# A change to a kernel

A Trainium2 kernel in raw Bass. Each change is traced through the code before it is run; then its result is given, and at the end why.

## The inputs

From the reference program:

~~~python
D_MODEL = 2048
BATCH = 1
SEQ = 256
DEPTH = 1
DEC_BATCH = 8
DEC_SEQ = 4
PAST_LEN = 256
PAGE_SIZE = 128
GDN_HEADS = 8
GDN_DK = 128
GDN_DV = 128
GDN_CONV = 4
GDN_CHUNK = 64
GDN_QK_W = GDN_HEADS * GDN_DK
GDN_V_W = GDN_HEADS * GDN_DV
DSA_HEADS = 8
DSA_KV_HEADS = 2
DSA_HEAD_DIM = 128
IDX_HEADS = 8
IDX_DIM = 64
IDX_SCALE = IDX_HEADS ** -0.5 * IDX_DIM ** -0.5
DSA_TOPK = 256
Q_BLOCK = 128
ROPE_THETA = 500000.0
ROPE_FRACTION = 4
D_FF = 5632
FFN_CONV = 3
NORM_EPS = 1e-6
kernel_name = "hybrid_gdn_dsa_convffn_decode_step"
~~~

The reference program's inputs, by name, type and shape:

~~~text
x_prompt: float32 [1, 256, 2048]
x_sample: float32 [8, 4, 2048]
c_prompt: float32 [1, 2048]
c_sample: float32 [8, 2048]
cache_k: float32 [1, 20, 128, 2, 128]
cache_v: float32 [1, 20, 128, 2, 128]
cache_idx_k: float32 [1, 20, 128, 64]
page_table: int32 [8, 2]
state_gdn: float32 [1, 8, 8, 128, 128]
state_gdn_conv: float32 [1, 8, 3, 3072]
state_ffn_conv: float32 [1, 8, 2, 11264]
w_ada: float32 [1, 2048, 12288]
b_ada: float32 [1, 12288]
g_norm1: float32 [1, 2048]
w_in: float32 [1, 2048, 10328]
w_gdn_conv: float32 [1, 4, 3072]
a_log: float32 [1, 8]
dt_bias: float32 [1, 8]
g_gdn_norm: float32 [1, 128]
w_gdn_out: float32 [1, 1024, 2048]
w_dsa_out: float32 [1, 1024, 2048]
w_o: float32 [1, 2048, 2048]
g_norm2: float32 [1, 2048]
w_up: float32 [1, 2048, 11264]
w_ffn_conv: float32 [1, 3, 11264]
b_ffn_conv: float32 [1, 11264]
w_down: float32 [1, 5632, 2048]
g_final: float32 [2048]
~~~

## The kernel

This version passes the check below. Parts that the changes do not touch are left out, as marked.

~~~python
from contextlib import ExitStack
import numpy as np
import concourse.bass as bass
from concourse import mybir
P = 128
D_MODEL, SEQ, DB, TS = 2048, 256, 8, 4
PAGE, PAST, NPOOL = 128, 256, 20
H, DK, CONV = 8, 128, 4
QH, KV, HD = 8, 2, 128
IH, ID = 8, 64
D_FF, FCONV = 5632, 3
ROPE_THETA, EPS = 500000.0, 1e-6
NS = DB * TS
N = SEQ + NS
NC = 1 + DB
NCP = NC + NC % 2
KT = D_MODEL // P
KS, CT = 4, 2
SLOT = KS * CT * P
RAW, RAW_A = 8, 4
RING, RING_A = 4, 2
QKV_T, Z_T, DSA_T = 3 * H, H, 16
FT = D_FF // P
FC = 4
NCH = FT // FC
HB = 4
LV = 7
# ... lines 28 to 32 left out
HI_F = (FCONV - 1) * DB
# ... lines 34 to 36 left out
V_GF = V_G2 + KT
V_WC = V_GF + KT
V_WF = V_WC + CONV * QKV_T
V_BF = V_WF + FCONV * 2 * FT
V_GN = V_BF + 2 * FT
V_ALL = V_GN + 1
PHASES = [("ada1", 2 * KT // CT * (KT // KS)), ("small", KT // KS), ("qkv", QKV_T // CT * (KT // KS)), ("z", Z_T // CT * (KT // KS)),
          ("dsa", DSA_T // CT * (KT // KS)), ("ada2", 4 * KT // CT * (KT // KS)),
          ("out", (KT // CT) * (2 * (KT // KS) + 2 * (H // KS))), ("wo", KT // CT * (KT // KS)),
          ("ffn", NCH * 2 * FC // CT * (KT // KS) + (NCH - 1) * KT // CT), ("last", KT // CT)]
BASE = {}
_b = 0
for _n, _c in PHASES:
# ... lines 50 to 55 stand in the diff
    c["ident"] = np.eye(P, dtype=f)
    c["ones"] = np.ones((P, P), f)
    j, i = np.meshgrid(np.arange(P), np.arange(P), indexing="ij")
    c["incl"] = (i >= j).astype(f)
    c["lev"] = np.stack([((i >> (l + 1)) == (j >> (l + 1))) & (((i >> l) & 1) == 1) & (((j >> l) & 1) == 0)
                         for l in range(LV)], 1).astype(f)
    js, is_ = np.meshgrid(np.arange(NS), np.arange(NS), indexing="ij")
    same = (js % DB) == (is_ % DB)
    tj, ti = js // DB, is_ // DB
    s = np.zeros((P, 4, NS), f)
# ... lines 66 to 77 left out
    for n, d in enumerate((HD, ID)):
        rot = d // 4
        half = rot // 2
# ... lines 81 to 108 left out
def decoder_step(nc, A, O):
    f32, f32r, i32 = mybir.dt.float32, mybir.dt.float32r, mybir.dt.int32
    ALU, ACT, AX = mybir.AluOpType, mybir.ActivationFunctionType, mybir.AxisListType
    ds = bass.ds
    ctx = ExitStack()
    with ctx:
        base0 = ((nc.sbuf_base + 31) // 32) * 32
        class Place:
            def __init__(self, at):
                self.at = at
            def take(self, name, shape, dt=f32):
                size = 4 * int(np.prod(shape[1:]))
                t = nc.alloc_sbuf_tensor_at(name, shape, dt, offset=self.at)
                self.at += (size + 31) // 32 * 32
                return t
# ... lines 124 to 137 left out
        vec = fixed.take("vec", [P, V_ALL])
        ada = fixed.take("ada", [P, 6 * KT, NC])
# ... lines 140 to 153 left out
        raw = [raw_a[:, r, :, :] for r in range(RAW_A)] + [raw_b[:, r, :, :] for r in range(RAW - RAW_A)]
# ... lines 155 to 157 left out
        pl = Place(rest_at)
# ... lines 159 to 202 left out
        gq = Place(tail_at)
# ... lines 204 to 241 left out
        dt_ = Place(tail_at)
# ... lines 243 to 261 left out
        assert du.at <= dsa_at + DSA_T * N * 4
        p_t = dt_.take("p_t", [P, 3, P])
        pn = dt_.take("pn", [NS, NS])
        pn_t = dt_.take("pn_t", [P, NS])
        o_n = dt_.take("o_n", [P, 2, P])
        o_ns = dt_.take("o_ns", [NS, P])
        rot_t = dt_.take("rot_t", [P, N])
        mp = Place(qkv_at + 2 * 4 * QH * N)
        mix = mp.take("mix_hi", [P, KT, N], f32r)
        mix_lo = mp.take("mix_lo", [P, KT, N], f32r)
# ... lines 272 to 287 stand in the diff
            return ctx.enter_context(nc.semaphore(name))
        raw_in = [sem(f"raw_in{i}") for i in range(RAW)]
        raw_free = [sem(f"raw_free{i}") for i in range(RAW)]
        hi_ready = sem("hi_ready")
        lo_ready, lo_dve = sem("lo_ready"), sem("lo_dve")
        ring_free = sem("ring_free")
        cond_cp = sem("cond_cp")
        cond_done = sem("cond_done")
        grp_free = [sem(f"grp_free{i}") for i in range(4)]
        c_in = sem("c_in")
        const_in, x_in, x_back, out_done = sem("const_in"), sem("x_in"), sem("x_back"), sem("out_done")
        c_ready = sem("c_ready")
        sq_ready, sq_used, ssq_ready, rs_ready = sem("sq_ready"), sem("sq_used"), sem("ssq_ready"), sem("rs_ready")
        h_t, h_hi_ready, h_lo_ready = sem("h_t"), sem("h_hi_ready"), sem("h_lo_ready")
        conv_y, conv_used = sem("conv_y"), sem("conv_used")
        small_done = sem("small_done")
        row_dve, row_act, row_tr = sem("row_dve"), sem("row_act"), sem("row_tr")
        G = {n: sem("gdn_" + n) for n in (
            "sq ssq rowm bc nrm br qk gram kt e d t1 t1t x xs dt t kss ra rt rs u us kend qkd sa S1 ks ssm rb sb o "
            "sin spout ssout dve").split()}
        X = {n: sem("dsa_" + n) for n in (
# ... lines 309 to 322 stand in the diff
        def grp(name, sets, g, i=0, per=0):
            return g % sets, gbase[name][g % sets] + g // sets + i * (per // sets)
        stretches, uses = [], [0] * RAW
        for first, end, size in ((0, BASE["ada2"], RAW), (BASE["ada2"], BASE["out"], RAW_A), (BASE["out"], NSLOTS, RAW)):
            stretches.append((first, end, size, list(uses)))
            for s_ in range(end - first):
                uses[s_ % size] += 1
        def raw_at(name, j, i=0, per=0):
            s_ = BASE[name] + j
            first, _, size, before = next(t for t in stretches if t[0] <= s_ < t[1])
            return (s_ - first) % size, before[(s_ - first) % size] + (s_ - first) // size + i * (per // size)
# ... lines 334 to 345 stand in the diff
            eng.wait_ge(raw_free[r], use + 2)
        GA, XA = 3, 1
        assert (GA * H + XA * QH) * CT == 4 * KT
        def split_at(name, j, i=0, per=0):
            s_ = BASE[name] + j
            return s_ % (RING_A if BASE["ada2"] <= s_ < BASE["out"] else RING), s_ + i * per
        LO_DVE = BASE["small"] // 2
        block = ctx.enter_context(nc.Block())
        @block.sync
        def _(sp):
            def load(r, use, slot):
# ... lines 357 to 362 stand in the diff
                    for r in range(size):
                        if r == RAW_A:
# ... lines 365 to 376 stand in the diff
                sp.dma_start(O["y"][:, k0 * N:k1 * N], x[:, k0:k1, :].rearrange("p k n -> p (k n)")).then_inc(out_done, 16)
            sp.wait_ge(out_done, 16 * (7 + 4))
            sp.wait_ge(G["spout"], 16 * (H + 1))
            sp.wait_ge(G["ssout"], 16 * (H + 1))
        @block.gpsimd
        def _(pool):
            for r in range(RAW):
                pool.sem_inc(raw_free[r], 1)
            pool.sem_inc(ring_free, RING)
            pool.sem_inc(sq_used, 2)
            pool.sem_inc(h_lo_ready, HB)
            def lo(name, j, i=0, per=0):
                r, _ = raw_at(name, j, i, per)
                q, cnt = split_at(name, j, i, per)
                pool.wait_ge(hi_ready, cnt + 1)
                nc.gpsimd.tensor_tensor(rest[r], raw[r], w_hi[q].bitcast(f32), ALU.subtract).then_inc(lo_ready, 1)
            def h_rest(base):
                with pool.Fori(0, KT // HB) as i:
                    for s_ in range(HB):
                        pool.wait_ge(h_hi_ready, i * HB + base + s_ + 1)
                        k = i * HB + s_
                        nc.gpsimd.tensor_tensor(h_lo[:, ds(k, 1), :].rearrange("p k n -> p (k n)"), hf[:, s_, :],
                                                h_hi[:, ds(k, 1), :].rearrange("p k n -> p (k n)").bitcast(f32),
                                                ALU.subtract).then_inc(h_lo_ready, 1)
# ... lines 401 to 405 left out
            nc.gpsimd.tensor_tensor(cact[:, :, 1, :], c_f[:, :, :], cact[:, :, 0, :].bitcast(f32), ALU.subtract).then_inc(c_ready, 1)
# ... lines 407 to 422 left out
        def _(act):
            A_ = nc.scalar.activation
            act.sem_inc(conv_used, 2)
            for g_ in range(4):
                act.sem_inc(grp_free[g_], 1)
            act.dma_start(c_f[:, :, :].rearrange("p k n -> p (k n)"), A["c"]).then_inc(c_in, 16)
            act.dma_start(consts[:, :], A["consts"]).then_inc(const_in, 16)
            act.dma_start(vec[:, :], A["vec"]).then_inc(const_in, 16)
            act.dma_start(heads_v[:, :], A["heads_v"]).then_inc(const_in, 16)
            act.dma_start(x[:, :, :].rearrange("p k n -> p (k n)"), A["x"]).then_inc(x_in, 16)
            act.dma_start(ptab[:, :], A["ptab"]).then_inc(X["load"], 16)
            def hi(name, j, i=0, per=0):
                r, use = raw_at(name, j, i, per)
                q, cnt = split_at(name, j, i, per)
                act.wait_ge(raw_in[r], use * 16 + 16)
                act.wait_ge(ring_free, cnt + 1 + (RING - RING_A if name == "ada2" else 0))
                A_(w_hi[q], raw[r], ACT.Copy).then_inc(hi_ready, 1)
# ... lines 440 to 442 left out
            A_(cact[:, :, 0, :], c_f[:, :, :], ACT.Copy).then_inc(c_ready, 1)
            def squares_of(n, i, s_, tile_done=None, before=0):
                if tile_done is not None:
                    act.wait_ge(tile_done, i * 2 + (before + s_ + 1))
                act.wait_ge(sq_used, i * 2 + n * KT + s_ + 1)
                A_(sq[:, s_, :], x[:, ds(i * 2 + s_, 1), :].rearrange("p k n -> p (k n)"),
                   ACT.Square).then_inc(sq_ready, 1)
            def rms(n):
# ... lines 451 to 455 left out
                A_(rsb[:, :], rsb[:, :], ACT.Exp, scale=-0.5).then_inc(rs_ready, 1)
            def h_round(base):
                with act.Fori(0, KT // HB) as i:
                    for s_ in range(HB):
                        act.wait_ge(h_t, i * HB + base + s_ + 1)
                        A_(h_hi[:, ds(i * HB + s_, 1), :].rearrange("p k n -> p (k n)"), hf[:, s_, :],
                           ACT.Copy).then_inc(h_hi_ready, 1)
# ... lines 463 to 468 left out
            act.wait_ge(const_in, 48)
# ... lines 470 to 474 left out
            act.dma_start(cst[:, :, 0:HI_S], A["gdn_hist"].rearrange("p (t n) -> p t n", t=QKV_T)).then_inc(const_in, 16)
            LA = 4
            def silu_tiles(g, i=0, per=0):
                for c in range(CT):
                    n = g * CT + c
                    t = i * (per * CT) + n
                    act.wait_ge(conv_y, t + 1)
# ... lines 482 to 508 left out
            def z_tiles(g, i=0, per=0):
                bs, _ = grp("z", 2, g)
# ... lines 511 to 540 left out
            def norms(n, m):
# ... lines 542 to 549 left out
                for c in range(3):
                    last = A_(br[:, c, :], bank[4 + c][:, 0:N], ACT.Copy)
# ... lines 552 to 555 left out
            with act.Fori(0, H) as h:
# ... lines 557 to 561 left out
                for l in range(1, LV):
# ... lines 563 to 565 left out
                    A_(x_p[:, :, :].rearrange("p c n -> p (c n)"), bank[4][:, 0:2 * P], ACT.Copy).then_inc(G["xs"], 1)
                    hi("ada2", l + 2, h, 4 * GA)
                for c in range(2):
# ... lines 569 to 571 left out
                    A_(r_p[:, :], bank[6][:, 0:P], ACT.Copy).then_inc(G["rs"], 1)
# ... lines 573 to 575 left out
                    A_(u_p[:, :], bank[6][:, 0:P], ACT.Copy).then_inc(G["us"], 1)
                    hi("ada2", LV + 2 + c, h, 4 * GA)
                act.wait_ge(G["o"], h + 1)
                act.dma_start(O["state_p"][ds(h, 1), :, :].rearrange("h p n -> (h p) n"), st_p[:, :]).then_inc(G["spout"], 16)
# ... lines 580 to 592 left out
            def gather(b, g):
                pid = act.value_load(ptab[0:1, 2 * b + g:2 * b + g + 1], min_val=0, max_val=NPOOL - 1)
                u = ID * (b % 2)
                act.dma_start(ik_c[u:u + ID, b // 2, PAGE * g:PAGE * (g + 1)],
                              A["cik"][ds(pid, 1), :, :].rearrange("s p n -> (s p) n")).then_inc(X["load"], 16)
                act.dma_start(kt_c[:, b, :, PAGE * g:PAGE * (g + 1)],
                              A["ck"][ds(pid, 1), :, :].rearrange("s p (k n) -> (s p) k n", k=KV)).then_inc(X["load"], 16)
                act.dma_start(v_c[:, b, g, :],
                              A["cv"][ds(pid, 1), :, :].rearrange("s p n -> (s p) n")).then_inc(X["load"], 16)
# ... lines 602 to 604 left out
            act.dma_start(O["k"], dsa[:, QH:QH + KV, :].rearrange("p k n -> p (k n)")).then_inc(out_done, 16)
            act.dma_start(O["v"], dsa[:, QH + KV:QH + 2 * KV, :].rearrange("p k n -> p (k n)")).then_inc(out_done, 16)
            act.dma_start(O["ik"], ikk[0:ID, :]).then_inc(out_done, 16)
# ... lines 608 to 612 left out
            A_(vtok_s[0:NS, :], bank[5][0:NS, 0:KV * HD], ACT.Copy).then_inc(X["vtd"], 1)
            for n in range(3 * IH):
                act.wait_ge(X["idx"], n + 1)
# ... lines 616 to 624 left out
            def sparse_head(h, last):
                j0 = 4 * GA * H
# ... lines 627 to 634 left out
                A_(p_t[:, :, :].rearrange("p c n -> p (c n)"), bank[5][:, 0:3 * P], ACT.Copy).then_inc(X["pts"], 1)
# ... lines 636 to 641 left out
            def gate_tiles(which, i, g0):
                bs, _ = grp("out", 4, 4 * g0 + which)
                wait_group(act, "out", 4 * g0 + which, i, 8)
                act.wait_ge(mix_done, i * 2 + g0 + 1)
                for c in range(CT):
                    last = A_(sg[:, which, c, :], bank[2 * bs + c][:, 0:N], ACT.Sigmoid)
                last.then_inc(g_sig, 1)
                act.wait_ge(g_sig, (i * 2 + g0) * 2 + which + 1)
                act.sem_inc(grp_free[bs], 1)
            act.wait_ge(out_done, 16 * 5)
            act.wait_ge(X["end"], QH)
            for j in range(LA):
                hi("out", j)
            def out_body(i, hold=0):
                for g0 in range(2):
                    for j in range(4):
                        hi("out", LA + 12 * g0 + j, i, 24)
                    gate_tiles(0, i, g0)
                    for j in range(4, 8):
                        hi("out", LA + 12 * g0 + j, i, 24)
                    gate_tiles(1, i, g0)
                    for j in range(8, 12):
                        hi("out", LA + 12 * g0 + j, i, 24)
            with act.Fori(0, 4) as i:
                out_body(i)
# ... lines 667 to 672 stand in the diff
                    for s_ in range(2):
                        squares_of(1, (j - 11) // 4, s_, x_done)
            for g in range(6, KT // 2):
                for s_ in range(2):
                    squares_of(1, g, s_, x_done)
# ... lines 678 to 718 stand in the diff
            V = nc.vector
            T_, S_, STT, CP = V.tensor_tensor, V.tensor_scalar, V.scalar_tensor_tensor, V.tensor_copy
            row = lambda a: a.rearrange("p k n -> p (k n)")
            def cond_copy(name, g, sets, i=0, per=0):
                wait_group(dve, name, g, i, per)
                CP(cond_t[:, :], bank[2 * (g % sets)][0:2 * NCP, 0:CT * P]).then_inc(cond_cp, 1)
            def cond_bias(name, g, sets, i=0, per=0):
                n0 = g + (2 * KT // CT if name == "ada2" else 0)
                dve.wait_ge(cond_done, i * per + (n0 + 1))
                t = i * (per * CT) + n0 * CT
                T_(ada[:, ds(t, CT), :], bank[2 * (g % sets) + 1][:, 0:CT * NCP].rearrange("p (c n) -> p c n", c=CT)[:, :, 0:NC],
                   vec[:, ds(t + V_BADA, CT)].unsqueeze(2).to_broadcast([P, CT, NC]), ALU.add).then_inc(grp_free[g % sets], 1)
            dve.sem_inc(mix_done, 1)
            def ada1_pair(first, i=0):
                for g in (first, first + 1):
                    for j in (4 * g + 1, 4 * g + 3):
                        r, _ = raw_at("ada1", j, i, 8)
                        q, n = split_at("ada1", j, i, 8)
                        dve.wait_ge(hi_ready, n + 1)
                        T_(rest[r], raw[r], w_hi[q].bitcast(f32), ALU.subtract).then_inc(lo_dve, 1)
# ... lines 739 to 741 left out
                    if g == 0:
                        dve.wait_ge(const_in, 48)
# ... lines 744 to 751 left out
            def scale_shift(n, sub):
# ... lines 753 to 757 left out
                with dve.Fori(0, KT // HB) as i:
# ... lines 759 to 770 left out
                    for s_ in range(HB):
                        k = i * HB + s_
                        sh = row(ada[:, ds(k + 3 * sub * KT, 1), :])
                        T_(hf[:, s_, SEQ:].rearrange("p (t b) -> p t b", b=DB), ht[:, s_, SEQ:].rearrange("p (t b) -> p t b", b=DB),
                           sh[:, 1:NC].unsqueeze(1).to_broadcast([P, TS, DB]), ALU.add).then_inc(h_t, 1)
# ... lines 776 to 779 left out
            dve.wait_ge(const_in, 64)
            def conv(psum, c, src, y, st, tile, tap0, taps, hist, ntile, keep):
                CP(src[:, c, taps - 1:taps - 1 + SEQ], psum[:, 0:SEQ])
                CP(row(st[:, ds(tile, 1), hist:hist + NS]), psum[:, SEQ:N])
                dve.drain()
                for w_ in range(taps):
                    wc = vec[:, ds(tile + (tap0 + w_ * ntile), 1)]
                    sp_ = src[:, c, w_:w_ + SEQ]
                    ss_ = row(st[:, ds(tile, 1), DB * w_:DB * w_ + NS])
                    if w_ == 0:
                        S_(y[:, c, 0:SEQ], sp_, wc, None, ALU.mult)
                        S_(y[:, c, SEQ:], ss_, wc, None, ALU.mult)
                        CP(row(keep[:, ds(tile, 1), :]), src[:, c, SEQ:SEQ + taps - 1])
                    else:
                        STT(y[:, c, 0:SEQ], sp_, wc, y[:, c, 0:SEQ], ALU.mult, ALU.add)
                        last = STT(y[:, c, SEQ:], ss_, wc, y[:, c, SEQ:], ALU.mult, ALU.add)
                    if w_ < taps - 1:
                        dve.drain()
                return last
            bs, _ = grp("small", 1, 0)
# ... lines 800 to 805 left out
            dve.sem_inc(grp_free[bs], 1)
            dve.sem_inc(small_done, 1)
            with dve.Fori(0, 6) as i:
                for g in range(2):
                    bs, _ = grp("qkv", 2, g)
                    wait_group(dve, "qkv", g, i, 2)
                    for c in range(CT):
                        t = i * 4 + 2 * g + c
                        dve.wait_ge(conv_used, t + 1)
                        conv(bank[2 * bs + c], c, cin, cy, cst, t, V_WC, CONV, HI_S, QKV_T, cpt).then_inc(conv_y, 1)
                    dve.drain()
                    dve.sem_inc(grp_free[bs], 1)
# ... lines 818 to 838 left out
            with dve.Fori(0, 4) as i:
                for g in range(2):
                    bs, _ = grp("dsa", 2, g)
                    wait_group(dve, "dsa", g, i, 2)
                    for c in range(CT):
                        last = CP(row(dsa[:, ds(i * 4 + 2 * g + c, 1), :]), bank[2 * bs + c][:, 0:N])
# ... lines 845 to 861 left out
            with dve.Fori(0, H) as h:
# ... lines 863 to 899 left out
                for l in range(1, LV):
# ... lines 901 to 928 left out
                    w_ = 4 if l < LV - 1 else 2
# ... lines 930 to 998 left out
            def accumulate(n):
                dve.wait_ge(X["rel"], n + 1)
                h_ = n % IH
                if n < 2 * IH:
                    out_, in_, w_ = sc_p[:, n // IH, :], rel[:, n % 2, 0:SEQ], iw_t[:, n // IH, h_:h_ + 1]
                else:
                    out_, in_, w_ = sc_s[:, :], rel[0:NS, n % 2, :], iw_s[:, h_:h_ + 1]
# ... lines 1006 to 1011 left out
            sets = [(sc_p[:, 0, :], wk_p[:, 0, :], top8[:, 0, :]), (sc_p[:, 1, :], wk_p[:, 1, :], top8[:, 1, :]),
# ... lines 1013 to 1041 left out
            s_, w_, t8 = sets[2]
# ... lines 1043 to 1072 left out
            with dve.Fori(0, QH) as h:
# ... lines 1074 to 1112 left out
                dve.sem_inc(X["end"], 1)
            dve.wait_ge(out_done, 16 * 5)
            with dve.Fori(0, 4) as i:
                for g0 in range(2):
                    for which in range(2):
                        bs, _ = grp("out", 4, 4 * g0 + 2 + which)
# ... lines 1119 to 1122 left out
                        dve.drain()
                        dve.sem_inc(grp_free[bs], 1)
                    for c in range(CT):
                        T_(mt[:, c, :], mt[:, c, :], sg[:, 1, c, :], ALU.add)
                    dve.drain()
                    for c in range(CT):
                        CP(row(mix[:, ds(i * 4 + 2 * g0 + c, 1), :]), mt[:, c, :])
                    dve.drain()
                    for c in range(CT):
                        k = i * 4 + 2 * g0 + c
# ... lines 1133 to 1206 stand in the diff
                    k = i * 2 + s_
                    xt = row(x[:, ds(k, 1), :])
                    last = STT(xt, xt, vec[:, ds(k + V_GF, 1)], rsb[:, :], ALU.mult, ALU.mult)
                dve.drain()
                dve.sem_inc(y_ready, 1)
        @block.tensor
        def _(pe):
            MM = nc.tensor.matmul
            row = lambda a: a.rearrange("p k n -> p (k n)")
            def tr(out, in_, n):
                return nc.tensor.transpose(out, in_, ident[0:n, 0:n])
            def wait_rest(name, j, i, per):
                _, cnt = split_at(name, j, i, per)
# ... lines 1220 to 1225 left out
            def cond(name, g, sets, s_, i=0, per=0):
                j = 4 * g + s_
                if s_ == 0:
                    n0 = g + (2 * KT // CT if name == "ada2" else 0)
                    pe.wait_ge(cond_cp, i * per + (n0 + 3 - sets))
                r, _ = raw_at(name, j, i, 4 * per)
# ... lines 1232 to 1238 left out
                for k in range(KS):
                    last = MM(out[0:NCP, 0:CT * P], cact[:, s_ * KS + k, 0, :], rest[r][:, k, :],
                              start=False, stop=(s_ * KS + k == KT - 1))
                    if k == 0:
                        last.then_inc(ring_free, 1)
                last.then_inc(raw_free[r], 1)
            def turn(name, g, sets, i=0, per=0):
                n0 = g + (2 * KT // CT if name == "ada2" else 0)
                bs, cnt = grp(name, sets, g, i, per)
                pe.wait_ge(cond_cp, i * per + (n0 + 3))
                pe.wait_ge(grp_free[bs], cnt + 1)
                for c in range(CT):
                    last = MM(bank[2 * bs + 1][:, c * NCP:(c + 1) * NCP], cond_t[:, c * P:(c + 1) * P],
                              cv["fold"][0:2 * NCP, :], start=True, stop=True)
                last.then_inc(cond_done, 1)
            def slot(name, j, hi_of, lo_of, banks, first, last_, i=0, per=0):
                r, _ = raw_at(name, j, i, per)
                q, cnt = split_at(name, j, i, per)
                pe.wait_ge(hi_ready, cnt + 1)
                for k in range(KS):
                    for c in range(CT):
                        w_ = w_hi[q][:, k, c * P:(c + 1) * P]
                        MM(banks[c][:, 0:N], w_, hi_of(k), start=(first and k == 0), stop=False)
                        ins = MM(banks[c][:, 0:N], w_, lo_of(k), start=False, stop=False)
                wait_rest(name, j, i, per)
                for k in range(KS):
                    for c in range(CT):
                        ins = MM(banks[c][:, 0:N], rest[r][:, k, c * P:(c + 1) * P], hi_of(k),
                                 start=False, stop=(last_ and k == KS - 1))
# ... lines 1268 to 1274 stand in the diff
                for s_ in range(nslots):
# ... lines 1276 to 1281 stand in the diff
            def norm_part(n, s_, i=0):
                pe.wait_ge(sq_ready, 2 * i + (n * KT + s_ + 1))
                MM(bank[7][:, 0:N], ones, sq[:, s_ % 2, :], start=(s_ == 0), stop=(s_ == KT - 1)).then_inc(sq_used, 1)
            def norm_end(n):
                pe.wait_ge(sq_used, (n + 1) * KT + 2)
                pe.sem_inc(ssq_ready, 1)
            pe.wait_ge(c_ready, 2)
            def ada1_pair(first, i=0):
                for g in (first, first + 1):
                    for s_ in range(KT // KS):
# ... lines 1292 to 1294 left out
                    if g == 0:
                        pe.wait_ge(const_in, 48)
# ... lines 1297 to 1314 left out
            for g in (DSA_T // CT - 2, DSA_T // CT - 1):
                bs, cnt = grp("dsa", 2, g)
                pe.wait_ge(grp_free[bs], cnt + 2)
            for m, bk in ((0, 2), (3, 3)):
                for c in range(3):
                    w_ = P if c < 2 else NS
# ... lines 1321 to 1423 left out
            for c in range(3):
                w_ = P if c < 2 else NS
# ... lines 1426 to 1428 left out
            for n in range(3 * IH):
# ... lines 1430 to 1441 left out
                ins.then_inc(X["idx"], 1)
            pe.wait_ge(X["rel"], 3 * IH)
            MM(bank[2][:, 0:N], rotm[:, 0, :], dsa[:, 0, :], start=True, stop=True).then_inc(X["rotq"], 1)
            with pe.Fori(0, QH) as h:
# ... lines 1446 to 1455 left out
                MM(bank[2][:, 0:N], rotm[:, 0, :], row(dsa[:, ds((h + 1) & (QH - 1), 1), :]), start=True, stop=True).then_inc(X["rotq"], 1)
# ... lines 1457 to 1484 left out
            pe.wait_ge(X["end"], QH)
            oh, ol = (lambda k: og_hi[:, k, :]), (lambda k: og_lo[:, k, :])
            dh, dl = (lambda k: do_hi[:, k, :]), (lambda k: do_lo[:, k, :])
            with pe.Fori(0, 4) as i:
                for g0 in range(2):
                    j = 12 * g0
                    group("out", 4, 4 * g0, j, 4, hh, hl, i, 8, 24)
                    group("out", 4, 4 * g0 + 1, j + 4, 4, hh, hl, i, 8, 24)
                    group("out", 4, 4 * g0 + 2, j + 8, 2, oh, ol, i, 8, 24)
                    group("out", 4, 4 * g0 + 3, j + 10, 2, dh, dl, i, 8, 24)
            pe.wait_ge(mix_done, KT // CT + 1)
            mh, ml = (lambda k: mix[:, k, :]), (lambda k: mix_lo[:, k, :])
            for g in range(KT // CT):
                group("wo", 3, g, 4 * g, 4, mh, ml)
                for s_ in range(CT * g - CT, CT * g):
                    if s_ >= 0:
                        norm_part(1, s_)
# ... lines 1502 to 1528 stand in the diff
    k, c = w.shape
    a = w.reshape(k // (KS * P), KS, P, c // (CT * P), CT * P)
    return a.transpose(3, 0, 2, 1, 4).reshape(c // (CT * P), k // (KS * P), P, SLOT)
def feature_major(a):
    t, f = a.shape
    return np.ascontiguousarray(a.reshape(t, f // P, P).transpose(2, 1, 0))
def columns(v):
    return v.reshape(-1, P).T
def kernel(**inputs):
    import concourse.bacc as bacc
    from concourse.bass_utils import run_bass_kernel_spmd
    I = {k: np.asarray(v) for k, v in inputs.items()}
# ... lines 1541 to 1548 left out
    half = 2 * KT // CT
# ... lines 1550 to 1556 left out
    up, dn = slots_of(I["w_up"][0], None), slots_of(I["w_down"][0], None)
# ... lines 1558 to 1563 left out
    stream = np.concatenate([parts[n] for n, _ in PHASES])
# ... lines 1565 to 1567 left out
    A = {
# ... lines 1569 to 1619 left out
~~~

## The check

Each version is built for the chip and then run in the instruction-level simulator with its race detector on. The run must end, and the outputs must be finite and agree with the reference within bounds. A version can fail by a data race, a semaphore race, a deadlock, NaN or inf, wrong values, a read of memory that it has not written, or a refusal by the build. The simulator fills memory that was never written with NaN and refuses most reads of bytes that still belong to an earlier tile.

## Change 1, to the kernel above

~~~diff
--- before.py
+++ after.py
@@ -50,6 +50,26 @@
     BASE[_n] = _b
     _b += _c
 NSLOTS = _b
+SUPERS = ((0, 4), (4, 4), (8, 3))
+_b = BASE["ffn"]
+for _n, (_c, _k) in enumerate(SUPERS):
+    BASE[f"up{_n}"] = _b
+    _b += _k * 2 * FC // CT * (KT // KS)
+    BASE[f"dn{_n}"] = _b
+    _b += _k * (KT // CT)
+assert _b == NSLOTS
+def ffn_slots():
+    per, up_of = 4 * (KT // KS) + KT // CT, (0, KT // KS, 2 * (KT // KS) + KT // CT, 3 * (KT // KS) + KT // CT)
+    out = []
+    for first, count in SUPERS:
+        for c in range(first, first + count):
+            for q in range(4):
+                at = BASE["ffn"] + (q * (KT // KS) if c == 0 else per * c - KT // CT + up_of[q])
+                out += [at + k for k in range(KT // KS)]
+        for m in range(KT // CT):
+            for c in range(first, first + count):
+                out.append(BASE["last"] + m if c == NCH - 1 else BASE["ffn"] + per * c + 3 * KT // CT + m)
+    return out
 def constants():
     f = np.float32
     c = {}
@@ -272,16 +292,16 @@
         sg = mp.take("sg", [P, 2, CT, N])
         mt = mp.take("mt", [P, CT, N])
         fp = Place(np_.at)
-        act_f = fp.take("act_f", [P, CT, N])
-        act_hi = fp.take("act_hi", [P, 2, FC, N], f32r)
-        act_lo = fp.take("act_lo", [P, 2, FC, N], f32r)
-        fst = fp.take("fst", [P, 2 * FT, HI_F + NS])
+        act_hi = fp.take("act_hi", [P, 4 * FC, N], f32r)
+        act_lo = fp.take("act_lo", [P, 4 * FC, N], f32r)
+        y_g = fp.take("y_g", [P, CT, N])
+        y_v = fp.take("y_v", [P, CT, N])
+        ftl = fp.take("ftl", [P, 2 * FT, HI_F])
         fpt = fp.take("fpt", [P, 2 * FT, FCONV - 1])
-        fin = fp.take("fin", [P, CT, FCONV - 1 + SEQ])
-        fy = fp.take("fy", [P, CT, N])
-        fsil = fp.take("fsil", [P, CT, N])
-        dtmp = fp.take("dtmp", [P, NS])
-        for q_ in (pl, gq, dt_, mp, fp):
+        fh = Place(max(fp.at, mp.at))
+        hcx = fh.take("hcx", [P, 2 * FT, NS])
+        htmp = fh.take("htmp", [P, 2 * FT, DB])
+        for q_ in (pl, gq, dt_, mp, fp, fh):
             assert q_.at <= nc.sbuf_usable_end, (q_.at, nc.sbuf_usable_end)
         bank = [ctx.enter_context(nc.psum_tensor(f"bank{i}", [P, 512], f32)) for i in range(8)]
         def sem(name):
@@ -309,14 +329,16 @@
             "load rot rotd clr sw vt vtd idx rel acc newk topk q rotq s m p pn pt ptm pts o on ot end outd ikn").split()}
         g_sig, mix_done = sem("g_sig"), sem("mix_done")
         x_done = sem("x_done")
-        sil_done, act_ready, down_done = sem("sil_done"), sem("act_ready"), sem("down_done")
+        tap_done, tap_used, y_done, sil_done = sem("tap_done"), sem("tap_used"), sem("y_done"), sem("sil_done")
+        act_done, act_hi_done, act_ready, down_done = sem("act_done"), sem("act_hi_done"), sem("act_ready"), sem("down_done")
+        hist_in, hist_z = sem("hist_in"), sem("hist_z")
         y_ready = sem("y_ready")
         used = [0] * 4
         gbase = {}
         for name, groups, sets in (("ada1", 2 * KT // CT, 2), ("small", 1, 1), ("qkv", QKV_T // CT, 2), ("z", Z_T // CT, 2),
                                    ("dsa", DSA_T // CT, 2), ("ada2", 4 * KT // CT, 1),
                                    ("out", 4 * (KT // CT), 4), ("wo", KT // CT, 3),
-                                   ("ffn", NCH * 2 * FC // CT + (NCH - 1) * KT // CT, 4), ("last", KT // CT, 3)):
+                                   ("up0", 16, 2), ("dn0", 8, 2), ("up1", 16, 2), ("dn1", 8, 2), ("up2", 12, 2), ("dn2", 8, 2)):
             gbase[name] = list(used)
             for s_ in range(sets):
                 used[s_] += (groups - s_ + sets - 1) // sets
@@ -334,12 +356,9 @@
         def wait_group(eng, name, g, i=0, per=0):
             if name == "out":
                 j, per_j = 12 * (g // 4) + (3, 7, 9, 11)[g % 4], 3 * per
-            elif name == "ffn":
-                n, m = divmod(g - 4, 12)
-                j = 4 * g + 3 if g < 4 else 16 + 24 * n + (3, 7, 8, 9, 10, 11, 12, 13, 14, 15, 19, 23)[m]
-                per_j = 2 * per
-            elif name == "last":
-                j, per_j = g, per
+            elif name[:2] == "dn":
+                k = SUPERS[int(name[2])][1]
+                j, per_j = k * g + k - 1, k * per
             else:
                 j, per_j = 4 * g + 3, 4 * per
             r, use = raw_at(name, j, i, per_j)
@@ -357,6 +376,9 @@
                 sp.wait_ge(raw_free[r], use + 1)
                 sp.dma_start(raw[r].rearrange("p k c -> p (k c)"),
                              A["stream"][ds(slot, 1), :, :].rearrange("s p n -> (s p) n")).then_inc(raw_in[r], 16)
+            def load_one(r, use, at):
+                sp.wait_ge(raw_free[r], use + 1)
+                sp.dma_start(raw[r].rearrange("p k c -> p (k c)"), A["stream"][at, :, :]).then_inc(raw_in[r], 16)
             for n, (first, end, size, before) in enumerate(stretches):
                 peel = 0
                 if n == 2:
@@ -365,12 +387,16 @@
                             sp.wait_ge(X["end"], QH)
                         load(r, before[r], first + r)
                     peel = 1
+                    end = BASE["ffn"]
                 loops = (end - first) // size
                 with sp.Fori(peel, loops) as i:
                     for r in range(size):
                         load(r, i + before[r], i * size + (first + r))
                 for r in range(end - first - loops * size):
                     load(r, before[r] + loops, first + loops * size + r)
+            for j, at in enumerate(ffn_slots()):
+                r, use = raw_at("ffn", j)
+                load_one(r, use, at)
             for part in range(4):
                 k0, k1 = part * KT // 4, (part + 1) * KT // 4
                 sp.wait_ge(y_ready, k1 // 2)
@@ -667,6 +693,8 @@
             bs, _ = grp("out", 4, 4 * (KT // CT) - 1)
             wait_group(act, "out", 4 * (KT // CT) - 1)
             act.dma_start(x[:, :, :].rearrange("p k n -> p (k n)"), A["x"]).then_inc(x_back, 16)
+            act.wait_ge(hist_z, 1)
+            act.dma_start(hcx[:, :, 0:HI_F], A["ffn_hist"].rearrange("p (t n) -> p t n", t=2 * FT)).then_inc(hist_in, 16)
             for j in range(LA, 32):
                 hi("wo", j)
                 if j >= 11 and j % 4 == 3:
@@ -678,41 +706,62 @@
             rms(1)
             for j in range(LA):
                 hi("ffn", j)
-            act.dma_start(fst[:, :, 0:HI_F], A["ffn_hist"].rearrange("p (t n) -> p t n", t=2 * FT)).then_inc(const_in, 16)
             h_round(KT)
-            def ffn_silu(c0, i):
-                for c in range(CT):
-                    t = i * FC + c0 + c
-                    act.wait_ge(conv_y, QKV_T + i * FC + c0 + c + 1)
-                    A_(fsil[:, c, :], fy[:, c, :], ACT.Silu,
-                       bias=vec[:, ds(t + V_BF, 1)]).then_inc(sil_done, 1)
-            for j in range(4):
-                hi("ffn", LA + j)
-            ffn_silu(0, 0)
-            for j in range(4, 12):
-                hi("ffn", LA + j)
-            ffn_silu(2, 0)
-            for j in range(12, 16):
-                hi("ffn", LA + j)
-            with act.Fori(0, NCH - 1) as i:
-                for j in range(4):
-                    hi("ffn", 16 + LA + j, i, 24)
-                ffn_silu(0, i + 1)
-                for j in range(4, 20):
-                    hi("ffn", 16 + LA + j, i, 24)
-                ffn_silu(2, i + 1)
-                for j in range(20, 24):
-                    hi("ffn", 16 + LA + j, i, 24)
-            for j in range(LA, KT // CT):
-                hi("last", j)
-                if j >= 5:
-                    for s_ in range(2):
-                        squares_of(2, j - 5, s_, down_done, (NCH - 1) * KT)
-            for g in range(3, KT // 2):
-                for s_ in range(2):
-                    squares_of(2, g, s_, down_done, (NCH - 1) * KT)
-            act.dma_start(O["ffn_tail_s"].rearrange("p (t n) -> p t n", t=2 * FT), fst[:, :, NS:]).then_inc(out_done, 16)
+            AC = ACT.Copy
+            def taps(name, g, y, t, i=0, per=0):
+                bs, _ = grp(name, 2, g)
+                wait_group(act, name, g, i, per)
+                for c in range(CT):
+                    A_(y[:, c, 0:SEQ], bank[2 * bs + c][:, 0:SEQ], AC, scale=vec[:, ds(t + (c + V_WF + (FCONV - 1) * 2 * FT), 1)])
+                for c in range(CT):
+                    A_(fpt[:, ds(t + c, 1), :].rearrange("p k n -> p (k n)"), bank[2 * bs + c][:, SEQ - FCONV + 1:SEQ], AC)
+                    last = A_(ftl[:, ds(t + c, 1), :].rearrange("p k n -> p (k n)"), bank[2 * bs + c][:, N - HI_F:N], AC)
+                last.then_inc(tap_done, 1)
+            def silu_pair(p, t):
+                act.wait_ge(y_done, p + 1)
+                act.wait_ge(act_done, p + 1)
+                for c in range(CT):
+                    last = A_(bank[4 + c][:, 0:N], y_g[:, c, :], ACT.Silu, bias=vec[:, ds(t + (c + V_BF), 1)])
+                last.then_inc(sil_done, 1)
+            def act_round(p, at):
+                act.wait_ge(act_done, p + 2)
+                for c in range(CT):
+                    last = A_(act_hi[:, ds(at + c, 1), :].rearrange("p k n -> p (k n)"), bank[6 + c][:, 0:N], AC)
+                last.then_inc(act_hi_done, 1)
+            for j in range(LA, 8):
+                hi("ffn", j)
+            for n, (first, count) in enumerate(SUPERS):
+                up = f"up{n}"
+                with act.Fori(0, count) as i:
+                    for half in range(2):
+                        g, j = 2 * half, 8 + 8 * half
+                        p, t = i * 2 + (2 * first + half), i * FC + (FC * first + CT * half)
+                        taps(up, g, y_g, t, i, 4)
+                        hi(up, j, i, 16)
+                        hi(up, j + 1, i, 16)
+                        silu_pair(p, t)
+                        hi(up, j + 2, i, 16)
+                        hi(up, j + 3, i, 16)
+                        taps(up, g + 1, y_v, t + FT, i, 4)
+                        hi(up, j + 4, i, 16)
+                        hi(up, j + 5, i, 16)
+                        act_round(p, i * FC + CT * half)
+                        hi(up, j + 6, i, 16)
+                        hi(up, j + 7, i, 16)
+                if n < len(SUPERS) - 1:
+                    with act.Fori(0, count) as i:
+                        for j in range(8, 16):
+                            hi(f"dn{n}", j, i, 8)
+            act.wait_ge(tap_done, 4 * NCH)
+            act.dma_start(O["ffn_tail_s"], ftl[:, :, :].rearrange("p t n -> p (t n)")).then_inc(out_done, 16)
             act.dma_start(O["ffn_tail_p"], fpt[:, :, :].rearrange("p t n -> p (t n)")).then_inc(out_done, 16)
+            k = SUPERS[-1][1]
+            for m in range(KT // CT):
+                for j in range(8 + k * m, min(8 + k * m + k, k * KT // CT)):
+                    hi("dn2", j)
+                act.wait_ge(down_done, (len(SUPERS) - 1) * (KT // CT) + m + 1)
+                for s_ in range(CT):
+                    squares_of(2, m, s_)
             rms(2)
         @block.vector
         def _(dve):
@@ -1133,74 +1182,90 @@
                         T_(row(mix_lo[:, ds(k, 1), :]), mt[:, c, :], row(mix[:, ds(k, 1), :]).bitcast(f32), ALU.subtract)
                     dve.drain()
                     dve.sem_inc(mix_done, 1)
-            def residual(psum, t, gate_tile, tmp):
-                xt, gt = row(x[:, ds(t, 1), :]), row(ada[:, ds(gate_tile, 1), :])
-                STT(xt[:, 0:SEQ], psum[:, 0:SEQ], gt[:, 0:1], xt[:, 0:SEQ], ALU.mult, ALU.add)
-                T_(tmp.rearrange("p (t b) -> p t b", b=DB), psum[:, SEQ:N].rearrange("p (t b) -> p t b", b=DB),
-                   gt[:, 1:NC].unsqueeze(1).to_broadcast([P, TS, DB]), ALU.mult)
-                dve.drain()
-                return T_(xt[:, SEQ:], xt[:, SEQ:], tmp, ALU.add)
+            V.memset(hcx[:, :, HI_F:], 0.0)
+            dve.drain()
+            dve.sem_inc(hist_z, 1)
+            def residual(bs, t, gate_tile):
+                tb = lambda a: a.rearrange("p (t b) -> p t b", b=DB)
+                for c in range(CT):
+                    xt, gt = row(x[:, ds(t + c, 1), :]), row(ada[:, ds(gate_tile + (t + c), 1), :])
+                    STT(xt[:, 0:SEQ], bank[2 * bs + c][:, 0:SEQ], gt[:, 0:1], xt[:, 0:SEQ], ALU.mult, ALU.add)
+                for c in range(CT):
+                    gt, ps = row(ada[:, ds(gate_tile + (t + c), 1), :]), bank[2 * bs + c][:, SEQ:N]
+                    T_(tb(ps), tb(ps), gt[:, 1:NC].unsqueeze(1).to_broadcast([P, TS, DB]), ALU.mult)
+                dve.drain()
+                for c in range(CT):
+                    xt = row(x[:, ds(t + c, 1), :])
+                    T_(xt[:, SEQ:], xt[:, SEQ:], bank[2 * bs + c][:, SEQ:N], ALU.add)
+                dve.drain()
             dve.wait_ge(x_back, 16)
+            dve.wait_ge(hist_in, 16)
+            h_old, h_new = hcx[:, :, 0:DB], hcx[:, :, DB:HI_F]
+            wf = lambda w_: vec[:, V_WF + w_ * 2 * FT:V_WF + (w_ + 1) * 2 * FT].unsqueeze(2).to_broadcast([P, 2 * FT, DB])
+            T_(htmp[:, :, :], h_new, wf(1), ALU.mult)
+            T_(h_old, h_old, wf(0), ALU.mult)
+            dve.drain()
+            T_(h_new, h_new, wf(0), ALU.mult)
+            T_(h_old, h_old, htmp[:, :, :], ALU.add)
             for g in range(KT // CT):
                 bs, _ = grp("wo", 3, g)
                 wait_group(dve, "wo", g)
-                for c in range(CT):
-                    t = 2 * g + c
-                    residual(bank[2 * bs + c], t, t + 2 * KT, mt[:, c, 0:NS]).then_inc(x_done, 1)
-                dve.drain()
+                residual(bs, 2 * g, 2 * KT)
                 dve.sem_inc(grp_free[bs], 1)
+                dve.sem_inc(x_done, 2)
+            dve.sem_inc(act_done, 1)
+            dve.sem_inc(sil_done, 1)
+            dve.sem_inc(act_hi_done, 1)
             scale_shift(1, 1)
             dve.drain()
-            V.memset(fin[:, :, 0:FCONV - 1], 0.0)
-            dve.wait_ge(const_in, 80)
-            def ffn_gate(g, idx, half, i, per):
-                bs, _ = grp("ffn", 4, g)
-                wait_group(dve, "ffn", g, idx, per)
-                for c in range(CT):
-                    t = i * FC + 2 * half + c
-                    conv(bank[2 * bs + c], c, fin, fy, fst, t, V_WF, FCONV, HI_F, 2 * FT, fpt)
-                    dve.drain()
-                    dve.sem_inc(conv_y, 1)
+            def taps(name, g, y, t, n_tap, i, per):
+                bs, _ = grp(name, 2, g)
+                ps = lambda c: bank[2 * bs + c]
+                w_of = lambda c, w_: vec[:, ds(t + (c + V_WF + w_ * 2 * FT), 1)]
+                wait_group(dve, name, g, i, per)
+                dve.wait_ge(tap_done, n_tap)
+                for c in range(CT):
+                    STT(y[:, c, SEQ:], ps(c)[:, SEQ:N], w_of(c, 2), row(hcx[:, ds(t + c, 1), :]), ALU.mult, ALU.add)
+                for c in range(CT):
+                    STT(y[:, c, 1:SEQ], ps(c)[:, 0:SEQ - 1], w_of(c, 1), y[:, c, 1:SEQ], ALU.mult, ALU.add)
+                dve.drain()
+                for c in range(CT):
+                    STT(y[:, c, SEQ + DB:], ps(c)[:, SEQ:N - DB], w_of(c, 1), y[:, c, SEQ + DB:], ALU.mult, ALU.add)
+                for c in range(CT):
+                    STT(y[:, c, 2:SEQ], ps(c)[:, 0:SEQ - 2], w_of(c, 0), y[:, c, 2:SEQ], ALU.mult, ALU.add)
+                dve.drain()
+                for c in range(CT):
+                    STT(y[:, c, SEQ + 2 * DB:], ps(c)[:, SEQ:N - 2 * DB], w_of(c, 0), y[:, c, SEQ + 2 * DB:], ALU.mult, ALU.add)
+                dve.drain()
                 dve.sem_inc(grp_free[bs], 1)
-            def ffn_val(g, idx, half, i, per):
-                bs, _ = grp("ffn", 4, g)
-                wait_group(dve, "ffn", g, idx, per)
-                for c in range(CT):
-                    t = i * FC + 2 * half + c
-                    dve.wait_ge(sil_done, t + 1)
-                    conv(bank[2 * bs + c], c, fin, fy, fst, t + FT, V_WF, FCONV, HI_F, 2 * FT, fpt)
-                    dve.drain()
-                    STT(act_f[:, c, :], fy[:, c, :], vec[:, ds(t + FT + V_BF, 1)], fsil[:, c, :], ALU.add, ALU.mult)
-                dve.drain()
-                dve.sem_inc(grp_free[bs], 1)
-                dst = (i & 1) * FC + 2 * half
-                ah = act_hi[:, :, :, :].rearrange("p a c n -> p (a c) n")[:, ds(dst, CT), :]
-                al = act_lo[:, :, :, :].rearrange("p a c n -> p (a c) n")[:, ds(dst, CT), :]
-                CP(ah, act_f[:, :, :])
-                dve.drain()
-                T_(al, act_f[:, :, :], ah.bitcast(f32), ALU.subtract)
+            def up_pair(name, half, first, i):
+                p, t = i * 2 + (2 * first + half), i * FC + (FC * first + CT * half)
+                at = i * FC + CT * half
+                dve.wait_ge(sil_done, p + 1)
+                taps(name, 2 * half, y_g, t, p * 2 + 1, i, 4)
+                dve.sem_inc(y_done, 1)
+                taps(name, 2 * half + 1, y_v, t + FT, p * 2 + 2, i, 4)
+                dve.wait_ge(sil_done, p + 2)
+                dve.wait_ge(act_hi_done, p + 1)
+                for c in range(CT):
+                    last = STT(bank[6 + c][:, 0:N], y_v[:, c, :], vec[:, ds(t + (c + FT + V_BF), 1)], bank[4 + c][:, 0:N], ALU.add, ALU.mult)
+                dve.drain()
+                dve.sem_inc(act_done, 1)
+                dve.wait_ge(act_hi_done, p + 2)
+                for c in range(CT):
+                    T_(row(act_lo[:, ds(at + c, 1), :]), bank[6 + c][:, 0:N], row(act_hi[:, ds(at + c, 1), :]).bitcast(f32), ALU.subtract)
                 dve.drain()
                 dve.sem_inc(act_ready, 1)
-            def ffn_down(name, sets, g, idx, per):
+            for n, (first, count) in enumerate(SUPERS):
+                with dve.Fori(0, count) as i:
+                    for half in range(2):
+                        up_pair(f"up{n}", half, first, i)
                 for m in range(KT // CT):
-                    bs, _ = grp(name, sets, g + m)
-                    wait_group(dve, name, g + m, idx, per)
-                    for c in range(CT):
-                        residual(bank[2 * bs + c], 2 * m + c, 2 * m + c + 5 * KT, dtmp[:, :])
-                        dve.drain()
-                        dve.sem_inc(down_done, 1)
+                    bs, _ = grp(f"dn{n}", 2, m)
+                    wait_group(dve, f"dn{n}", m)
+                    residual(bs, 2 * m, 5 * KT)
                     dve.sem_inc(grp_free[bs], 1)
-            ffn_gate(0, 0, 0, 0, 0)
-            ffn_val(1, 0, 0, 0, 0)
-            ffn_gate(2, 0, 1, 0, 0)
-            ffn_val(3, 0, 1, 0, 0)
-            with dve.Fori(0, NCH - 1) as i:
-                ffn_gate(4, i, 0, i + 1, 12)
-                ffn_val(5, i, 0, i + 1, 12)
-                ffn_down("ffn", 4, 6, i, 12)
-                ffn_gate(14, i, 1, i + 1, 12)
-                ffn_val(15, i, 1, i + 1, 12)
-            ffn_down("last", 3, 0, 0, 0)
+                    dve.sem_inc(down_done, 1)
             dve.wait_ge(rs_ready, 3)
             with dve.Fori(0, KT // 2) as i:
                 for s_ in range(2):
@@ -1268,7 +1333,7 @@
                         if k == 0 and c == 0:
                             ins.then_inc(ring_free, 1)
                 ins.then_inc(raw_free[r], 1)
-            def group(name, sets, g, j0, nslots, hi_t, lo_t, i=0, per_g=0, per_j=0, norm=None):
+            def group(name, sets, g, j0, nslots, hi_t, lo_t, i=0, per_g=0, per_j=0, norm=None, chunk=None):
                 bs, cnt = grp(name, sets, g, i, per_g)
                 banks = (bank[2 * bs], bank[2 * bs + 1])
                 pe.wait_ge(grp_free[bs], cnt + 1)
@@ -1276,6 +1341,8 @@
                     if norm is not None:
                         pe.wait_ge(h_lo_ready, norm * KT + HB + (s_ + 1) * KS)
                         pe.wait_ge(h_hi_ready, norm * KT + (s_ + 1) * KS)
+                    if chunk is not None:
+                        pe.wait_ge(act_ready, 2 * (chunk + s_) + 2)
                     slot(name, j0 + s_, lambda k: hi_t(s_ * KS + k), lambda k: lo_t(s_ * KS + k), banks,
                          s_ == 0, s_ == nslots - 1, i, per_j)
             hh, hl = (lambda k: h_hi[:, k, :]), (lambda k: h_lo[:, k, :])
@@ -1502,27 +1569,27 @@
             for s_ in range(KT - CT, KT):
                 norm_part(1, s_)
             norm_end(1)
-            def down(name, sets, g, j, chunk, i, per_g, per_j):
-                pe.wait_ge(act_ready, chunk * 2 + 2)
-                par = (chunk & 1) * FC
-                ah = act_hi[:, :, :, :].rearrange("p a c n -> p (a c) n")
-                al = act_lo[:, :, :, :].rearrange("p a c n -> p (a c) n")
-                for m in range(KT // CT):
-                    group(name, sets, g + m, j + m, 1, lambda k: row(ah[:, ds(par + k, 1), :]), lambda k: row(al[:, ds(par + k, 1), :]),
-                          i, per_g, per_j)
-                    for s_ in range(CT * m - 2 * CT, CT * m - CT):
-                        if name == "last" and s_ >= 0:
-                            norm_part(2, s_)
-            for g in range(4):
-                group("ffn", 4, g, 4 * g, 4, hh, hl, norm=None if g else 1)
-            with pe.Fori(0, NCH - 1) as i:
-                group("ffn", 4, 4, 16, 4, hh, hl, i, 12, 24)
-                group("ffn", 4, 5, 20, 4, hh, hl, i, 12, 24)
-                down("ffn", 4, 6, 24, i, i, 12, 24)
-                group("ffn", 4, 14, 32, 4, hh, hl, i, 12, 24)
-                group("ffn", 4, 15, 36, 4, hh, hl, i, 12, 24)
-            down("last", 3, 0, 0, NCH - 1, 0, 0, 0)
-            for s_ in range(KT - 2 * CT, KT):
+            ah, al = (lambda k: act_hi[:, k, :]), (lambda k: act_lo[:, k, :])
+            for n, (first, count) in enumerate(SUPERS):
+                up, dn = f"up{n}", f"dn{n}"
+                if n == 0:
+                    for g in range(4):
+                        group(up, 2, g, 4 * g, 4, hh, hl, norm=None if g else 1)
+                peel = 1 if n == 0 else 0
+                with pe.Fori(0, count - peel) as i:
+                    for g in range(4):
+                        group(up, 2, g + 4 * peel, 4 * g + 16 * peel, 4, hh, hl, i, 4, 16)
+                if n < len(SUPERS) - 1:
+                    with pe.Fori(0, KT // CT // 2) as i:
+                        for m in range(2):
+                            group(dn, 2, m, count * m, count, ah, al, i, 2, 2 * count, chunk=first)
+                else:
+                    for m in range(KT // CT):
+                        group(dn, 2, m, count * m, count, ah, al, chunk=first)
+                        for s_ in range(CT * m - CT, CT * m):
+                            if s_ >= 0:
+                                norm_part(2, s_)
+            for s_ in range(KT - CT, KT):
                 norm_part(2, s_)
             norm_end(2)
 def slots_of(w, tiles):
~~~

### Trace

1. The diff, in order.
   - Host: `SUPERS` and the bases `up0..dn2`; `ffn_slots()` gives the load order.
   - SBUF: `act_hi/act_lo` grow to 16 tiles; `y_g, y_v, ftl, hcx, htmp` are new; `fst, fin, fy, fsil, act_f, dtmp` go.
   - Semaphores: `tap_done, y_done, act_done, act_hi_done, hist_in, hist_z` and others are new. `gbase` uses 2 sets for each new phase.
   - `wait_group` gets a `dn` branch.
   - SP: loops stop at `BASE["ffn"]`, then static loads follow.
   - ACT: history DMA, `taps`, `silu_pair`, `act_round`, new `hi` schedule, norm-2 squares.
   - DVE: `residual` per group, history terms, `taps`, `up_pair`.
   - PE: `group` gains `chunk`; super loops; norm-2 parts one group behind.

2. Slot totals. up0 = 4·16 = 64, dn0 = 32, up1 = 64, dn1 = 32, up2 = 48, dn2 = 24; the sum is 264. The old phases give 176 + 80 + 8 = 264, so the assert holds. For `ffn_slots`, chunk c ≥ 1 starts at 24c−8 with gate and value at +0, +4, +16, +20, and down slot m of chunk c is 24c+24+m, except for the last chunk, where it is `BASE["last"] + m`. That matches the old stream layout. The stretch from `out` to `ffn` has 96+32 = 128 slots, a multiple of 8, and `raw_at("ffn", j)` continues it.

3. History: is `hcx` complete before use? DVE zeroes columns 16..31, drains and raises `hist_z`; ACT waits and loads 0..15; DVE waits `hist_in` 16. Token 0 needs old·w0 + new·w1, which is `h_old + htmp`; token 1 needs new·w0. The drain separates the second pair from the first. Values are right, and later drains precede the first `taps`.

4. Can ACT and DVE meet in a bank? DVE waits `tap_done` ≥ 2p+1, then 2p+2; ACT adds one at the end of each `taps`. For p = 0, 1 and 21 the waits are 1/2, 3/4 and 43/44, total 44 = 4·NCH. Banks 4/5: `silu_pair(p)` waits `act_done` p+1, meaning pair p−1 is consumed, since DVE seeds 1. Banks 6/7: DVE writes after `act_hi_done` p+1, ACT reads after `act_done` p+2, and DVE reads again after `act_hi_done` p+2. No overlap appears. `y_v` of pair p+1 is written after `act_round(p)`, which follows its reader. Closed.

5. Operand legality: each new `STT` and `T_` has at most one PSUM tensor input (`bank[4 + c]` beside SBUF `y_v`; `ps` beside `gt`). All PSUM writes are fp32, a 4-byte dtype, as the Trainium skill's PSUM page requires of VectorE and ScalarE. Bank 7 returns to `norm_part(2, 0)` only after dn2 has waited `act_ready` 22, after the last read of pair 21.

6. Reuse of `act_hi` by up1: `act_round` for p = 8 needs `act_done` 10, which DVE reaches only after the eight dn0 residuals, each behind `wait_group`. PE reads are finished. The `dn` wait uses slot k·g+k−1: for dn0, g=7 it is 31; for dn2 it is 23. Correct.

7. Does the `hi` schedule cover every slot? Before up0, slots 0..7. The up0 loop reaches 8..71, i.e. dn0 0..7. The dn0 loop gives 8..39, i.e. up1 0..7. The same pattern ends with up2 giving 8..55, i.e. dn2 0..7. The dn2 steps give 8..10, 11..13, 14..16, 17..19, 20..22, 23. Nothing is missed or doubled.

8. Does the ring allow this lookahead inside the loops? `pool.sem_inc(ring_free, RING)` seeds 4 and PE adds one per slot, while `hi` waits `cnt + 1`. So `hi` of slot s needs PE to have entered slot s−4. In up0 i=0, `hi` 12 needs slot 8 (group 2, bank set 0), freed by DVE after y_g's `taps`; ACT has already done that part. In the last up2 trip, `hi` for dn2 4, 5 needs dn2 slots 0, 1, with `act_ready` 18 and 20, both present before the last pair. `hi` for dn2 6, 7 needs slots 2, 3; slot 2 waits `act_ready` 22, raised after the last `act_round`, which ACT has already issued. No block there.

9. The dn2 tail: can ACT pass `hi("dn2", j)` at m = 0? k = 3, so the code is `for j in range(8, 11): hi("dn2", j)`, and only then `squares_of(2, 0, s_)`.
   - `hi` 8 needs PE slot 4, which is in group 1. Allowed.
   - `hi` 9 needs slot 5, the last of group 1. Allowed.
   - `hi` 10 needs the `ring_free` increment of slot 6. Slot 6 = 3·2 + 0 is the first slot of group 2.

10. What does PE do before slot 6? Its order is group 0 (slots 0..2, norm range −2..−1 skipped), group 1 (slots 3..5), then `for s_ in range(CT * m - CT, CT * m)` with m=1, i.e. `norm_part(2, 0)` and `norm_part(2, 1)`, then group 2. `norm_part(2, 0)` waits `sq_ready` ≥ 2·16+0+1 = 33. Norms 0 and 1 supplied 32. The 33rd comes only from `squares_of(2, 0, 0)` on ACT, which stands behind `hi("dn2", 10)`.

11. Could a spare count in `ring_free` rescue it? The printed `slot` adds one per slot and `cond` one per slot; the seed is 4, equal to the four `w_hi` buffers. The wo phase tests the same edge: `hi("wo", 11)` needs slot 7, the last of group 1, just before PE's `norm_part(1, 0)`, so it passes with no margin. The old tail did `hi("last", 5)`, needing slot 1, before the first squares, with norm parts two groups behind. Here slot 6 lies one past the norm wait. PE waits in program order, and an ACT wait holds the later squares on its stream. The cycle is ACT `ring_free` → PE slot 6 → PE `sq_ready` 33 → ACT squares.

12. Space: new fp buffers add about 2.7 KB, and `hcx` plus `htmp` 14080 bytes beyond the larger of `fp.at` and `mp.at`. The base addresses are in left-out lines, so the total cannot be formed.

13. Weighing: the pair pipeline, banks, values and load order close. The cycle in steps 9 to 11 depends on no timing and is met on every schedule once dn2 group 1 ends. A space refusal is only possible. The forecast is a hang in the final down projection.

Verdict before the run: it deadlocks (chance of passing: 4 in 100).

### Result

The version deadlocked.

~~~text
DeadlockException: Deadlock detected!
simulate(): machine quiescent with 19 timeline(s) still parked — deadlock:
  Core 0: PE waits for ACT, ACT waits for PE.
  The program has branches, so an instruction said to be still to come may never run.
  Core 0: PE is stuck at I-13635 (Matmult, kernel.py:1351): sq_ready (Sem132) is 32 and must be >= 33. ACT I-4128 (Activation, kernel.py:474) would add 1, but comes 2 instructions after I-4125, where ACT is stuck; 15 more instructions would add to it.
  Core 0: ACT is stuck at I-4125 (Activation, kernel.py:4
~~~

## Trying a fix

Steps 9 to 11 found it: PE at `sq_ready` 32 of 33 is `norm_part(2, 0)` after group 1, and ACT, cut off in the message, likely stands at `hi("dn2", 10)`. The norm parts must trail two groups, as before the change; the lookahead stays.

~~~diff
--- before.py
+++ after.py
@@ -1587,8 +1587,8 @@
                     for m in range(KT // CT):
                         group(dn, 2, m, count * m, count, ah, al, chunk=first)
-                        for s_ in range(CT * m - CT, CT * m):
+                        for s_ in range(CT * m - 2 * CT, CT * m - CT):
                             if s_ >= 0:
                                 norm_part(2, s_)
-            for s_ in range(KT - CT, KT):
+            for s_ in range(KT - 2 * CT, KT):
                 norm_part(2, s_)
             norm_end(2)
~~~

After group m, PE now needs the squares of group m-2. ACT's last `hi` before them is slot 3m+4, which needs slot 3m, the first of group m, already entered. `sq_used` for those squares counts norm parts of group m-3, issued after group m-1. Parts 0 to 11 run in the loop and 12 to 15 in the tail, so `norm_end(2)` still gets 50. What remains is a fault in the untested tail or wrong values. Chance of passing: 89 in 100.

The patched version passed the check.

The run confirms that the loop and tail of norm parts complete with values in bounds; the patched version was not run on a chip. The patch cures the fault, giving up some interleaving: norm parts 10 to 15 all follow group 7, instead of 12 to 15. Two groups of lag are needed only because the lookahead was kept whole: by count, stopping ACT's first stretch of `hi` at 9 and shifting the later ones would also do. "slot 3m+4" fails at m = 7, where `min` stops at 23.

## Why change 1 failed

The message's "ACT waits for PE" points to the `ring_free` wait: near the first squares, `raw_in` comes from SP and `down_done` from DVE, and `sq_used` already stands at 34 where 33 is asked. The rule comes from the code's waits: work that PE waits for may not stand on ACT behind a `hi` whose `ring_free` count needs a later PE slot. Before the change, `last` used one slot per group and its norm parts ran two groups behind, which kept this order. The Trainium skill's hang page lists an unsatisfiable set of semaphore waits as a cause of hangs, so a chip would hang too.

The trace in hindsight. The forecast was right, and steps 9 and 10 decided it. Recounted, 264 slots, `tap_done` 43/44 for pair 21, the 14080 bytes of `hcx` and `htmp`, and the `hi` ranges up to 23 hold. Step 11's comparison with `wo` holds as well. Step 12 could not form the space total because base addresses are left out; the build reached simulation, so no refusal for space occurred. Step 11 took four `w_hi` buffers from an allocation that is left out, but the seed of 4 is printed. The other closed steps fit the patched version, which passed.

To carry over. When a change alters how many weight slots one output group uses, how far the prefetch runs ahead, or where the consumer waits, recount for each group which slot the prefetching engine's last ring wait needs, and check that the consumer reaches that slot before it waits for work queued behind the prefetch.
